# A change to a kernel

A Trainium2 kernel in Tile for eight cores. Each change is traced through the code before it is run; then its result is given, and at the end why.

## The inputs

From the reference program:

~~~python
D_MODEL = 1024
BATCH = 1
SEQ = 512
DEPTH = 1
CHUNK = 64
MEM_LEN = 256
NORM_EPS = 1e-6
GN_EPS = 1e-5
LRU_W = 512
LRU_BLOCKS = 8
LRU_BW = LRU_W // LRU_BLOCKS
CONV_W = 4
LRU_C = 8.0
CA_HEADS = 8
CA_HD = 64
CA_PREV = 8
CA_BAND = (CA_PREV + 1) * CHUNK
REL_CLIP = 128
RET_HEADS = 8
RET_HD = 64
RET_VD = 64
DIFF_HEADS = 4
DIFF_HD = 64
DIFF_VD = 2 * DIFF_HD
Q_BLOCK = 128
MX_HEADS = 4
MX_HD = 128
N_GROUPS = 4
EXP_PER_GROUP = 8
N_EXPERTS = N_GROUPS * EXP_PER_GROUP
TOP_K = 2
D_EXPERT = 512
MOE_BLOCK = 256
N_BRANCH = 4
BRANCH_W = 512
SPLIT_WIDTHS = (
    LRU_W, LRU_W,
    CA_HEADS * CA_HD, CA_HEADS * CA_HD, CA_HEADS * CA_HD,
    RET_HEADS * RET_HD, RET_HEADS * RET_HD, RET_HEADS * RET_VD, RET_HEADS * RET_VD,
    DIFF_HEADS * 2 * DIFF_HD, DIFF_HEADS * 2 * DIFF_HD, DIFF_HEADS * DIFF_VD,
    N_BRANCH * D_MODEL,
)
IN_COLS = sum(SPLIT_WIDTHS)
kernel_name = "hybrid_lru_chunkattn_retention_diffattn_hmoe"
~~~

The reference program's inputs, by name, type and shape, before any split over the cores:

~~~text
x: bfloat16 [1, 512, 1024]
mem: bfloat16 [1, 256, 1024]
norm_mix: bfloat16 [1, 1024]
w_in: bfloat16 [1, 1024, 10240]
conv_w: bfloat16 [1, 4, 512]
conv_b: bfloat16 [1, 512]
lru_wa: bfloat16 [1, 8, 64, 64]
lru_ba: bfloat16 [1, 512]
lru_wx: bfloat16 [1, 8, 64, 64]
lru_bx: bfloat16 [1, 512]
lru_lambda: bfloat16 [1, 512]
ca_rel_bias: bfloat16 [1, 8, 257]
diff_lambda: bfloat16 [1, 4, 64]
diff_subln: bfloat16 [1, 128]
w_branch: bfloat16 [1, 4, 512, 1024]
w_out: bfloat16 [1, 1024, 1024]
norm_mem: bfloat16 [1, 1024]
mem_norm: bfloat16 [1024]
w_mq: bfloat16 [1, 1024, 512]
w_mk: bfloat16 [1, 1024, 512]
w_mv: bfloat16 [1, 1024, 512]
w_mo: bfloat16 [1, 512, 1024]
norm_ffn: bfloat16 [1, 1024]
w_group: bfloat16 [1, 1024, 4]
b_group: bfloat16 [1, 4]
w_router: bfloat16 [1, 1024, 32]
b_router: bfloat16 [1, 32]
w1: bfloat16 [1, 32, 1024, 512]
w3: bfloat16 [1, 32, 1024, 512]
w2: bfloat16 [1, 32, 512, 1024]
final_norm: bfloat16 [1024]
~~~

## The kernel

This version passes the check below. Parts that the changes do not touch are left out, as marked.

~~~python
import numpy as np
import ml_dtypes
import concourse.bass as bass
from concourse import mybir
BF = mybir.dt.bfloat16
FH = mybir.dt.float16
F32 = mybir.dt.float32
U32 = mybir.dt.uint32
ALU = mybir.AluOpType
ACT = mybir.ActivationFunctionType
AX = mybir.AxisListType
ALLC = ("core_a", "core_b", "hbm")
GROUPS = [list(range(8))]
NEG = -1.0e30
CAP = 72
NXB = (512 - 1) // CAP
def input_shard_spec():
    return {
        "conv_w": (None, None, ALLC),
        "conv_b": (None, ALLC),
        "lru_wa": (None, ALLC, None, None),
        "lru_ba": (None, ALLC),
# ... lines 23 to 45 left out
    dec = np.where(q2 >= k, q2 - k, 1.0e6).astype(np.float32)
    slopes = 2.0 ** (-8.0 * np.arange(1, 5) / 4)
    logg = np.log(1.0 - 2.0 ** (-5.0 - np.arange(8)))
    pc = np.zeros((8, 128, 2), np.float32)
# ... lines 50 to 54 left out
def kernel(tc, ins, outs):
    nc = tc.nc
    cb_d, dec_d, pc_d = _consts(nc)
    V, S, G, PE = nc.vector, nc.scalar, nc.gpsimd, nc.tensor
    mm = PE.matmul
    def stt(out, in0, scalar, in1, op0, op1, **kw):
        return V.scalar_tensor_tensor(out, in0, scalar, in1, op0, op1, **kw)
    with tc.sbuf_pool(name="base", bufs=1) as base, \
         tc.sbuf_pool(name="arena", bufs=1) as ar, \
         tc.psum_pool(name="ps", bufs=6) as pp:
        def ps(shape, dt=F32):
            return pp.tile(shape, dt, tag="ps", bufs=6, name="ps")
        def warm(n):
            pw = ps([128, 512])
            for _ in range(n):
                mm(pw[:], wz[:, 0:128], wz[:])
        def T(shape, dt, name):
            return base.tile(shape, dt, name=name)
        KB = 1024
        class Region:
            def __init__(self, start, size):
                self.start, self.end, self.cur = start, start + size, start
            def __call__(self, shape, dt, name, bufs=1, tag=None):
                n = int(np.prod(shape[1:])) * mybir.dt.size(dt)
                n = (n + 31) // 32 * 32
                o = self.cur
                self.cur += n * bufs
                assert self.cur <= self.end, (name, self.cur, self.end)
                return ar.tile(shape, dt, name=name, tag=tag or name, bufs=bufs, offset=o)
        RB = Region(0, 64 * KB)
# ... lines 85 to 91 left out
        mo = None
        def load_expert(reg, e, a=None):
            a = a or reg([128, 8, 512], BF, f"w1_{e}")
            b = reg([128, 8, 512], BF, f"w3_{e}")
            c = reg([128, 4, 1024], BF, f"w2_{e}")
            nc.sync.dma_start(out=a[:], in_=ins["w1"][0, e].rearrange("(k p) n -> p k n", p=128))
            nc.sync.dma_start(out=b[:], in_=ins["w3"][0, e].rearrange("(k p) n -> p k n", p=128))
            nc.sync.dma_start(out=c[:], in_=ins["w2"][0, e].rearrange("(k p) n -> p k n", p=128))
            ew[e] = (a, b, c)
        cb = T([128, 1152], BF, "cb")
        ident, jrev, abase = cb[:, 0:128], cb[:, 128:256], cb[:, 256:768]
        tri, blk, ones = cb[:, 768:896], cb[:, 896:1024], cb[:, 1024:1152]
        identh = T([128, 128], FH, "identh")
# ... lines 105 to 108 left out
        prm = T([128, 48], F32, "prm")
        pc = T([128, 2], F32, "pc")
# ... lines 111 to 121 left out
        lg = T([128, 40], F32, "lg")
        thr = T([128, 16], F32, "thr")
        it32 = T([128, 96], F32, "it32")
        sy = T([128, 8, 3, 64], FH, "sy")
        sg = T([128, 8, 4, 64], FH, "sg")
        skv = T([128, 256], FH, "skv")
        ry = T([128, 8, 3, 64], FH, "ry")
        rg = T([128, 8, 4, 64], FH, "rg")
        rkv = T([128, 8, 256], FH, "rkv")
        G_MEM, G_FFN, G_FIN = 0, 8, 16
        CB, CS = 64 * KB, 100 * KB
        if True:
            RX = Region(CB, 16 * KB)
            R1 = Region(CB + 16 * KB, CS - 16 * KB)
            RL = Region(CB, 16 * KB)
            Q = R1
            ET = mybir.EngineType
# ... lines 139 to 191 left out
            frd = nc.dram_tensor("frow_d", [640], BF)
            off = dict(ax=0, ag=512, bq=1024, bk=1536, bv=2048, cq=2560, ck=3072, cv=3584, cg=4096, dq=4608, dk=5120, dv=5632, g=6144)
            def wsl(start, n):
                return ins["w_in"][0, :, bass.ds(start, n)].rearrange("(k p) n -> p k n", p=128)
# ... lines 196 to 202 left out
            def load2(wt, lo, hi):
                nc.sync.dma_start(out=wt[:, :, 0:64], in_=wsl(pid * 64 + off[lo], 64))
                nc.sync.dma_start(out=wt[:, :, 64:128], in_=wsl(pid * 64 + off[hi], 64))
# ... lines 206 to 214 left out
            def rstd_pow(out, ssum, n, eps):
                t = base.tile(list(ssum.shape), F32, tag="rsm", bufs=4, name="rsm")
                V.tensor_scalar(t[:], ssum, 1.0 / n, eps, ALU.mult, ALU.add)
                G.tensor_tensor(out, t[:], mh[0:ssum.shape[0], 0:ssum.shape[1]], ALU.pow)
# ... lines 219 to 275 left out
            def proj(wt):
                p = ps([128, 512])
                for k in range(8):
                    mm(p[:], wt[:, k], hT[:, k], start=(k == 0), stop=(k == 7))
                return p
            islope = Q([128, 128], BF, "islope")
            dcw = Q([128, 4, 128], FH, "dcw")
            vv = Q([128, 4, 256], FH, "vv")
            def s8(ap):
                return ap.rearrange("p (s c) -> p s c", s=8)
            p = proj(w3t)
# ... lines 287 to 291 left out
            def params():
                pt = ps([128, 48], BF)
                PE.transpose(pt[:], prow[:], ident[0:48, 0:48])
                V.tensor_copy(prm[:], pt[:])
                V.tensor_scalar(lr[hi64, 6:8], prm[hi64, 30:32], 0.5, None, ALU.mult)
                for j in range(4):
                    V.tensor_scalar(dcw[:, j], ident, prm[:, 25 + j:26 + j], None, ALU.mult)
                V.tensor_scalar(sub8[:], prm[:, 24:25], 0.8, None, ALU.mult)
            nsp = lr[hi64, 5:6]
            sp_ = Q([128, 8], F32, "sp_")
            def lc(i):
                return sp_[hi64, i:i + 1]
            def f_sp0():
                stt(lc(0), lamc[hi64], -1.0, lamc[hi64], ALU.mult, ALU.min)
                S.activation(lc(1), lc(0), ACT.Exp)
                V.tensor_scalar(lr[hi64, 3:4], lamc[hi64], -1.0, 0.0, ALU.mult, ALU.max)
            def f_sp1():
                V.tensor_scalar(lc(2), lc(1), 2.0, None, ALU.add)
                V.reciprocal(lc(3), lc(2))
                stt(lc(4), lc(1), 2.0, lc(3), ALU.mult, ALU.mult)
                S.activation(lc(5), lc(4), ACT.Exp)
                V.tensor_scalar(lc(6), lc(1), 1.0, None, ALU.add)
            def f_sp2():
                V.tensor_tensor(lc(2), lc(6), lc(5), ALU.add)
                V.tensor_tensor(lc(0), lc(6), lc(5), ALU.subtract)
                V.reciprocal(lc(3), lc(2))
                V.tensor_tensor(lc(0), lc(0), lc(3), ALU.mult)
                stt(lc(4), lc(0), 2.0, lc(4), ALU.mult, ALU.add)
            def f_sp3():
                V.tensor_tensor(lr[hi64, 4:5], lc(4), lr[hi64, 3:4], ALU.add)
                V.tensor_scalar(nsp, lr[hi64, 4:5], -4.0, None, ALU.mult)
            def f_p1():
                p = proj(w1t)
                S.copy(xr[hi64, 3:515], p[hi64])
                V.tensor_copy(cq[0:64], p[0:64])
            cgt = Q([128, 4, 64], F32, "cgt")
            cgs = Q([128, 4, 64], F32, "cgs")
            def f_v(t):
                p = ps([128, 320])
                for k in range(8):
                    mm(p[:], hT[:, k, 128 * t:128 * t + 128], wvt[:, k], start=(k == 0), stop=(k == 7))
                if t % 2 == 0:
                    S.copy(vv[:, t], p[:, 0:256])
                else:
                    V.tensor_copy(vv[:, t], p[:, 0:256])
                S.activation(cgt[:, t], p[:, 256:320], ACT.Tanh, scale=0.5)
                stt(cgs[:, t], cgt[:, t], 1.0, p[:, 256:320], ALU.add, ALU.mult)
            def f_conv():
                p = ps([128, 512])
                for j in range(4):
                    mm(p[:], dcw[:, j], xr[:, j:j + 512], start=(j == 0), stop=(j == 3))
                S.activation(xc[hi64], p[hi64], ACT.Identity, bias=prm[hi64, 29:30])
# ... lines 344 to 348 left out
            def f_lru1():
                pr, pi = ps([128, 512]), ps([128, 512])
                mm(pr[:], wlr[:, 0], xc[:])
                mm(pi[:], wlr[:, 1], xc[:])
                S.activation(tr[hi64], pr[hi64], ACT.Tanh, bias=lr[hi64, 6:7], scale=0.5)
                S.activation(ti[hi64], pi[hi64], ACT.Tanh, bias=lr[hi64, 7:8], scale=0.5)
            def f_lru2():
                S.activation(av[hi64], tr[hi64], ACT.Exp, bias=nsp, scale=nsp)
                S.activation(tt_[hi64], tr[hi64], ACT.Tanh, bias=nsp, scale=nsp)
                S.activation(tr[hi64], av[hi64], ACT.Square)
                stt(cv[hi64], ti[hi64], 1.0, xc[hi64], ALU.add, ALU.mult)
            def f_lru3():
                stt(tt_[hi64], tr[hi64], 1.0, tt_[hi64], ALU.add, ALU.mult)
            def f_lru4():
                S.activation(tr[hi64], tt_[hi64], ACT.Sqrt, scale=-0.25)
            def f_lru5():
                V.tensor_tensor(cv2[hi64], cv[hi64], tr[hi64], ALU.mult)
                V.tensor_tensor_scan(hs[hi64], av[hi64], cv2[hi64], 0.0, ALU.mult, ALU.add)
                stt(sy[hi64, :, 0, :], s8(hs[hi64]), 0.5, s8(g1[hi64]), ALU.mult, ALU.mult)
            def f_p2():
                p = proj(w2t)
                V.tensor_copy(xg[hi64], p[hi64])
                S.mul(ck[0:64], p[0:64], 0.125)
                G.tensor_tensor(g1[hi64], xg[hi64], xg[hi64], ALU.mult)
                G.tensor_scalar(g2[hi64], g1[hi64], 0.044715, 1.0, ALU.mult, ALU.add)
                G.tensor_tensor(g1[hi64], g2[hi64], xg[hi64], ALU.mult)
            def f_gelu():
                S.activation(g2[hi64], g1[hi64], ACT.Tanh, scale=0.7978845608028654)
                stt(g1[hi64], g2[hi64], 1.0, xg[hi64], ALU.add, ALU.mult)
            def f_gate(j):
                p = ps([128, 512])
                for k in range(8):
                    mm(p[:], wgt[:, k, 128 * j:128 * j + 128], hT[:, k], start=(k == 0), stop=(k == 7))
                S.activation(sg[:, :, j, :], s8(p[:]), ACT.Tanh, scale=0.5)
# ... lines 383 to 388 left out
            def A1(n):
                w, i = tiles[n]
                nk = 128 * (i + 1)
                if i == 3:
                    pos[w] = pp.tile([128, 512], F32, tag="ac", bufs=2, name="ac")
                qt, bl, br = (bq, jrev, brev[:]) if w == 0 else (dq, islope[:], abase)
                sp = ps([128, 512])
                mm(sp[:, 0:nk], qt[:, 128 * i:128 * i + 128], bdk[:, 0:nk], start=True, stop=False)
                mm(sp[:, 0:nk], bl, br[:, 512 - nk:512], start=False, stop=True)
                V.tensor_reduce(sts[n][:, 0:1], sp[:, 0:nk], axis=AX.X, op=ALU.max, negate=True)
                S.activation(pes[n % 3][:, 0:nk], sp[:, 0:nk], ACT.Exp, bias=sts[n][:, 0:1], accum_out=sts[n][:, 1:2])
            def A2(n):
                nk = 128 * (tiles[n][1] + 1)
                V.reciprocal(sts[n][:, 2:3], sts[n][:, 1:2])
                V.tensor_scalar(pns[n % 3][:, 0:nk], pes[n % 3][:, 0:nk], sts[n][:, 2:3], None, ALU.mult)
            def B(n):
                w, i = tiles[n]
                nk = 128 * (i + 1)
                ptp = ps([128, 512], FH)
                for kb in range(i + 1):
                    PE.transpose(ptp[:, 128 * kb:128 * kb + 128], pns[n % 3][:, 128 * kb:128 * kb + 128], identh[:])
                if n in (0, 3, 4):
                    S.copy(pTs[n % 3][:, 0:nk], ptp[:, 0:nk])
                else:
                    V.tensor_copy(pTs[n % 3][:, 0:nk], ptp[:, 0:nk])
            def C(n):
                w, i = tiles[n]
                for kb in range(i + 1):
                    lv = vv[:, kb, 0:128] if w == 0 else vv[:, kb, 128:256]
                    mm(pos[w][:, 128 * i:128 * i + 128], lv, pTs[n % 3][:, 128 * kb:128 * kb + 128], start=(kb == 0), stop=(kb == i))
                if i == 0:
                    if w == 0:
                        V.tensor_copy(sy[0:64, :, 0, :], s8(pos[w][0:64]))
                    else:
                        S.copy(sy[:, :, 2, :], s8(pos[w][:]))
            sd = Q([128, 4, 512], FH, "sd")
            dtab = dec
            on0 = Q([128, 4, 64], F32, "on0")
            on = Q([128, 4, 2, 64], FH, "on")
            def f_ret1(kb):
                nq = 512 - 128 * kb
                sp = ps([128, 512])
                mm(sp[:, 0:nq], ck[:, 128 * kb:128 * kb + 128], cq[:, 128 * kb:512])
                V.tensor_tensor(sd[:, kb, 0:nq], sp[:, 0:nq], dtab[:, 0:nq], ALU.mult)
            def f_ret2():
                po = ps([128, 4, 64])
                for i in range(4):
                    for kb in range(i + 1):
                        mm(po[:, i], sd[:, kb, 128 * (i - kb):128 * (i - kb) + 128], vv[:, kb, 64:128], start=(kb == 0), stop=(kb == i))
                bs = Q([128, 4, 6], F32, "bs")
                ba = Q([128, 4, 2], F32, "ba")
                for i in range(4):
                    V.bn_stats(bs[:, i], po[:, i])
                for i in range(4):
                    V.bn_aggr(ba[:, i], bs[:, i])
                rc = Q([128, 4], F32, "rc")
                rct = Q([128, 4], F32, "rct")
                V.tensor_scalar(rct[:], ba[:, :, 1], 1e-5, None, ALU.add)
                G.tensor_tensor(rc[:], rct[:], mh[:, 0:4], ALU.pow)
                return po, ba, rc
            def f_ret2b(po, ba, rc):
                for i in range(4):
                    V.tensor_scalar(on0[:, i], po[:, i], ba[:, i, 0:1], rc[:, i:i + 1], ALU.subtract, ALU.mult)
                for d in range(2):
                    stt(on[:, :, d], on0[:], 0.5, cgs[:], ALU.mult, ALU.mult)
            def f_ret3():
                ptp = ps([128, 512], FH)
                for i in range(4):
                    PE.transpose(ptp[:, 128 * i:128 * i + 128], on[:, i].rearrange("p a b -> p (a b)"), identh[:])
                S.copy(sy[:, :, 1, :], s8(ptp[:]))
            msm = Q([128, 2], F32, "msm")
            mT = Q([128, 8, 128], FH, "mT")
            memn = memt[:].bitcast(FH)
            mmf = Q([128, 8], F32, "mmf")
            def f_mem1():
                S.activation(mT[:].rearrange("p a b -> p (a b)"), memt[:], ACT.Square, accum_out=msm[:, 0:1])
                rstd_pow(msm[:, 1:2], msm[:, 0:1], 1024.0, 1e-6)
                V.tensor_copy(mmf[:], mmem[:])
            def f_mem2a():
                V.tensor_scalar(memn, memt[:], msm[:, 1:2], None, ALU.mult)
            def f_mem2b():
                for kh in range(2):
                    pt = ps([128, 4, 128], FH)
                    for k4 in range(4):
                        PE.transpose(pt[:, k4], memn.rearrange("p (c k) -> p k c", k=8)[:, 4 * kh + k4], identh[:])
                    V.tensor_tensor(mT[:, 4 * kh:4 * kh + 4], pt[:], mmf[:, 4 * kh:4 * kh + 4].unsqueeze(2).to_broadcast([128, 4, 128]), ALU.mult)
            def f_mem3():
                pk = ps([128, 2, 128])
                for k in range(8):
                    mm(pk[:, 0], wmk[:, k], mT[:, k], start=(k == 0), stop=(k == 7))
                for k in range(8):
                    mm(pk[:, 1], mT[:, k], wmv[:, k], start=(k == 0), stop=(k == 7))
                S.copy(skv[:].rearrange("p (a b) -> p a b", a=2), pk[:])
            def f_x():
                pt = ps([128, 8, 64], BF)
                for k in range(8):
                    PE.transpose(pt[:, k], xmy[:, 128 * k:128 * k + 128], ident[0:64, 0:64])
                S.copy(xT[:], pt[:])
                V.tensor_scalar(id2[:], ident, 2.0, None, ALU.mult)
            dl = Q([128, 8], F32, "dl")
            dlt = Q([128, 64], F32, "dlt")
            def f_dlam1():
                for i in range(2):
                    stt(dlt[:], dlam[:, 2 * i], 1.0, dlam[:, 2 * i + 1], ALU.mult, ALU.mult, accum_out=dl[:, i:i + 1])
                S.activation(dl[:, 2:4], dl[:, 0:2], ACT.Exp)
            def f_dlam2():
                V.tensor_sub(dl[:, 4:5], dl[:, 3:4], dl[:, 2:3])
                V.tensor_scalar(nlam[:], dl[:, 4:5], 0.2, None, ALU.subtract)
# ... lines 497 to 503 left out
            f_p2(); C(0); B(1); f_lru1()
            V.memset(brev[hi64, 448:512], NEG)
            A1(4); A2(3); f_lru2()
            f_gate(0); f_mem2a(); C(1); B(2)
            A1(5); A2(4)
            f_gelu(); f_lru3(); f_lru4()
            S.activation(dtab[:], dec[:], ACT.Exp, scale=pc[:, 1:2])
            C(2); B(3); f_mem2b()
            A1(6); A2(5)
            f_ret1(0); f_ret1(1); f_mem3(); C(3); B(4); f_ret1(2); f_ret1(3); f_dlam1()
            A1(7); A2(6)
            r2 = f_ret2(); f_lru5(); f_x(); C(4); B(5)
            f_gate(1); f_ret2b(*r2); f_dlam2(); A2(7); C(5); B(6); B(7)
            f_ret3(); C(6); C(7)
        ms.__exit__(None, None, None)
        with tc.collective(replica_groups=GROUPS, shared_outs=[ry[:], rg[:], rkv[:]], sems=3) as cc:
            s1, s2, s3 = cc.sems
            cc.remote_dma_broadcast_einops(ry[:], sy[:], remote_sem=s3, rearrange="R p S j c -> S p R j c")
            f_gate(2)
            f_gate(3)
            S.copy(wmo[0:1, 0, 0:1], ident[0:1, 0:1])
            V.memset(lg[:], NEG)
            G.iota(thr[:], pattern=[[CAP, 16]], base=CAP, channel_multiplier=0, allow_small_or_imprecise_dtypes=True)
            G.iota(it32[:], pattern=[[1, 96]], base=0, channel_multiplier=0, allow_small_or_imprecise_dtypes=True)
            wmqh = wmq[:].bitcast(FH)
            for k in range(8):
                V.tensor_scalar(wmqh[:, k], wmq[:, k], prm[:, G_MEM + k:G_MEM + k + 1], None, ALU.mult)
            cc.remote_dma_broadcast_einops(rkv[:], skv[:], remote_sem=s1, repeat="R p c -> S p R c")
            cc.remote_dma_broadcast_einops(rg[:], sg[:], remote_sem=s2, rearrange="R p S j c -> S p R j c")
            cc.wait_inc(s3, 16, acquire=[ry[:]])
            nc.sync.dma_start(out=wmo[:], in_=ins["w_mo"][0].rearrange("(k p) n -> p k n", p=128))
            load_expert(lambda sh, dt, nm: T(sh, dt, nm), 0)
            R2 = Region(CB, CS)
            Q = R2
            load_expert(R2, 1)
            E2 = Region(R2.cur, 24 * KB)
            R2.cur += 24 * KB
            E3 = Region(0, 24 * KB)
            def fl(t):
                return t[:].rearrange("p a b -> p (a b)")
            def gk(b):
                return rg[:, 2 * b:2 * b + 2].rearrange("p r j c -> p (r j c)")
# ... lines 546 to 555 left out
            def ab(d):
                ds_ = slice(128 * d, 128 * d + 128)
                for r in range(8):
                    mm(pb[:, d], wab[0:64, r, ds_], ry[0:64, r, 0, :], start=(r == 0), stop=(r == 7))
                    mm(pa[:, d], wab[hi64, r, ds_], ry[hi64, r, 0, :], start=(r == 0), stop=(r == 7))
# ... lines 561 to 566 left out
            rstd_pow(sv[:], pss[:], 128.0, 1e-5)
            cc.wait_inc(s1, 16, acquire=[rkv[:]])
            cc.wait_inc(s2, 16, acquire=[rg[:]])
            for d in range(6):
                ab(d)
            rd = Q([64, 4, 64], F32, "rd")
            V.tensor_tensor(rd[:], ident[0:64, 0:64].unsqueeze(1).to_broadcast([64, 4, 64]), sv[:].unsqueeze(2).to_broadcast([64, 4, 64]), ALU.mult)
        if True:
# ... lines 575 to 583 left out
            po = [pp.tile([128, 4, 64], F32, tag="ac", bufs=2, name="ac") for _ in range(2)]
# ... lines 585 to 592 left out
            mg = Q([128, 8, 64], FH, "mg")
            V.tensor_add(fl(mg), m[1][:], m[2][:])
            x1h = Q([128, 8, 64], FH, "x1h")
            x1 = Q([128, 8, 64], F32, "x1")
            x1l = Q([128, 8, 64], FH, "x1l")
            sq1 = Q([128, 8, 64], BF, "sq1")
            for d in range(8):
# ... lines 600 to 609 left out
            def gain(col):
                return prm[:, col:col + 8].unsqueeze(2).to_broadcast([128, 8, 64])
            def norm_sums(sq):
                pn_ = ps([128, 1])
                for hh in range(2):
                    for d in range(8):
                        mm(pn_[64 * hh:64 * hh + 64, :], sq[:, d], ones[:, 0:1], start=(d == 0), stop=(d == 7))
                return pn_
# ... lines 618 to 632 left out
            px = [pp.tile([128, 4, 64], F32, tag="ac", bufs=2, name="ac") for _ in range(2)]
# ... lines 634 to 658 left out
            for d in range(8):
# ... lines 660 to 662 left out
                for k in range(4):
                    mm(pz, wmo[:, k, 128 * d:128 * d + 128], om[:, k], start=False, stop=(k == 3))
            def gainh(col, hh):
                return prm[:, col + 4 * hh:col + 4 * hh + 4].unsqueeze(2).to_broadcast([128, 4, 64])
            for hh in range(2):
# ... lines 668 to 686 left out
            for hh in range(2):
                for d in range(8):
                    mm(plg[64 * hh:64 * hh + 64], xh[:, d], wrt[:, d], start=(d == 0), stop=False)
                for d in range(8):
                    mm(plg[64 * hh:64 * hh + 64], xl[:, d], wrt[:, d], start=False, stop=(d == 7))
            rT = Q([128, 8, 512], FH, "rT")
            rW = Q([128, 8, 4], F32, "rW")
            stt(lg[:, 0:4], plg[:, 0:4], r2[:], brt[:, 0:4], ALU.mult, ALU.add)
            stt(lg[:, 8:40], plg[:, 4:36], r2[:], brt[:, 4:36], ALU.mult, ALU.add)
            gm = Q([128, 8], F32, "gm")
            gi = Q([128, 8], U32, "gi")
# ... lines 698 to 710 left out
            ei = Q([128, 8], U32, "ei")
            elf = el[:].rearrange("p g e -> p (g e)")
            V.max(em[:], elf)
            wv = Q([128, 6], F32, "wv")
            V.tensor_sub(wv[:, 0:1], em[:, 1:2], em[:, 0:1])
            S.activation(wv[:, 1:2], wv[:, 0:1], ACT.Exp)
            S.activation(junk[:, 0:1], junk[:, 1:2], ACT.Silu)
            V.max_index(ei[:], em[:], elf)
            eif = Q([128, 2], F32, "eif")
            V.tensor_copy(eif[:], ei[:, 0:2])
            stt(wv[:, 2:3], wv[:, 1:2], 1.0, ng[:, 1:2], ALU.add, ALU.mult)
            V.reciprocal(wv[:, 3:4], wv[:, 2:3])
            V.tensor_tensor(wv[:, 4:5], wv[:, 3:4], wv[:, 1:2], ALU.mult)
            sW = Q([128, 32], F32, "sW")
# ... lines 725 to 730 left out
            load_expert(E2, 2, w1_2)
            load_expert(E3, 3)
            warm(10)
            with tc.collective(replica_groups=GROUPS, shared_outs=[rT[:], rW[:]], sems=2) as cc:
                s1, s2 = cc.sems
                cc.remote_dma_broadcast_einops(rT[:], tS[:], remote_sem=s1, repeat="R p f -> S p R f")
                cc.remote_dma_broadcast_einops(rW[:], sW[:].rearrange("p (s g) -> p s g", s=8), remote_sem=s2, rearrange="R p S g -> S p R g")
                cc.wait_inc(s1, 16, acquire=[rT[:]])
                cc.wait_inc(s2, 16, acquire=[rW[:]])
            Q = Region(24 * KB, 32 * KB)
            R3 = Region(CB, 24 * KB)
            R4 = Region(CB + 24 * KB, 24 * KB)
            ovf = Region(56 * KB, 8 * KB)([128, 8, 8, 64], FH, "ovf")
            for d in range(8):
                S.copy(ovf[:, d].rearrange("p s c -> p (s c)"), wz[:])
            msk = Q([128, 8, 4], BF, "msk")
            V.tensor_scalar(msk[:], rW[:], 0.0, None, ALU.is_gt)
            ppos = ps([128, 8, 4])
            mm(ppos[:], tri, msk[:], start=True, stop=False)
            pcnt = ps([128, 4])
            for r in range(8):
                mm(pcnt[:], blk, msk[:, r], start=(r == 0), stop=(r == 7))
            for r in range(7):
                mm(ppos[:, r + 1:8], blk, msk[:, r].unsqueeze(1).to_broadcast([128, 7 - r, 4]), start=False, stop=(r == 6))
            slot = Q([128, 32], F32, "slot")
            stt(slot[:], ppos[:].rearrange("p a b -> p (a b)"), 1.0, msk[:].rearrange("p a b -> p (a b)"), ALU.add, ALU.mult)
            slot1 = Q([128, 32], F32, "slot1")
            V.tensor_scalar(slot1[:], slot[:], 1.0, None, ALU.subtract)
            ith = Q([128, CAP], FH, "ith")
            V.tensor_copy(ith[:], it32[:, 0:CAP])
            oh = Q([128, 8, 4, CAP], FH, "oh")
            xe = Q([128, 8, 4 * CAP], FH, "xe")
            def gather():
                acc = [ps([128, 4 * CAP]) for _ in range(6)] + [pp.tile([128, 4 * CAP], F32, tag="ac", bufs=2, name="ac") for _ in range(2)]
                for r in range(8):
                    for e in range(4):
                        V.tensor_scalar(oh[:, r, e], ith[:], slot1[:, 4 * r + e:4 * r + e + 1], None, ALU.is_equal)
                    for d in range(4):
                        mm(acc[2 * d][:], rT[0:64, r, 128 * d:128 * d + 128], oh[0:64, r].rearrange("p e c -> p (e c)"), start=(r == 0), stop=(r == 7))
                        mm(acc[2 * d + 1][:], rT[hi64, r, 128 * d:128 * d + 128], oh[hi64, r].rearrange("p e c -> p (e c)"), start=(r == 0), stop=(r == 7))
                for d in range(4):
                    S.copy(xe[:, d], acc[2 * d][:])
                    V.tensor_copy(xe[:, 4 + d], acc[2 * d + 1][:])
            rWh = Q([128, 8, 4], FH, "rWh")
            V.tensor_copy(rWh[:], rW[:])
            cmx = Q([128, 1], F32, "cmx")
            cge = Q([128, 16], F32, "cge")
            nxf = Q([128, 1], F32, "nxf")
            nxi = Q([128, 1], mybir.dt.int32, "nxi")
            V.tensor_reduce(cmx[:], pcnt[:], axis=AX.X, op=ALU.max)
            V.tensor_scalar(cge[:, 0:NXB], thr[:, 0:NXB], cmx[:], None, ALU.is_lt)
            V.reduce_sum(nxf[:], cge[:, 0:NXB], axis=AX.X)
            V.tensor_copy(nxi[:], nxf[:])
            gather()
            nx = nc.values_load(nxi[0:1, 0:1], min_val=0, max_val=NXB)
            ot = Q([CAP, 4, 512], FH, "ot")
            wsl_ = Q([CAP, 4], F32, "wsl")
            ye = Q([CAP, 4, 1024], FH, "ye")
            sls = [Q([128, 4, CAP], F32, f"sl{i}") for i in range(2)]
            hds = [Q([128, 4, CAP], FH, f"hd{i}") for i in range(2)]
            def f_ot(e, ot=ot):
                pt = ps([CAP, 512], FH)
                for r in range(8):
                    PE.transpose(pt[:, 64 * r:64 * r + 64], oh[0:64, r, e], identh[0:64, 0:64])
                S.copy(ot[:, e], pt[:])
            def f_wsl(wsl_=wsl_):
                pws = ps([CAP, 4])
                for e in range(4):
                    for r in range(8):
                        mm(pws[:, e:e + 1], oh[0:64, r, e], rWh[0:64, r, e:e + 1], start=(r == 0), stop=(r == 7))
                V.tensor_copy(wsl_[:], pws[:])
            def f_hu(e):
                w1e, w3e, w2e = ew[e]
                ph_, pu = ps([128, 4, CAP]), ps([128, 4, CAP])
                cs = slice(e * CAP, e * CAP + CAP)
                for pz, wz_ in ((ph_, w1e), (pu, w3e)):
                    for f in range(4):
                        for k in (0, 4, 1, 5, 2, 6, 3, 7):
                            mm(pz[:, f], wz_[:, k, 128 * f:128 * f + 128], xe[:, k, cs], start=(k == 0), stop=(k == 7))
                S.activation(sls[e % 2][:], ph_[:], ACT.Silu)
                V.tensor_tensor(hds[e % 2][:], sls[e % 2][:], pu[:], ALU.mult)
            def f_w2(e, ye=ye, wsl_=wsl_):
                w1e, w3e, w2e = ew[e]
                for n in range(2):
                    py = ps([CAP, 512])
                    for f in range(4):
                        mm(py[:], hds[e % 2][:, f], w2e[:, f, 512 * n:512 * n + 512], start=(f == 0), stop=(f == 3))
                    if n == 0:
                        S.activation(ye[:, e, 0:512], py[:], ACT.Copy, scale=wsl_[:, e:e + 1])
                    else:
                        V.tensor_scalar(ye[:, e, 512:1024], py[:], wsl_[:, e:e + 1], None, ALU.mult)
# ... lines 822 to 832 left out
            f_w2(2)
            f_w2(3)
            mo.__exit__(None, None, None)
            R5 = Region(CB + 48 * KB, 16 * KB)
            ot2 = R5([CAP, 4, 512], FH, "ot2")
            ye2 = R5([CAP, 4, 1024], FH, "ye2")
            wsl2 = R5([CAP, 4], F32, "wsl2")
            with tc.If(nx > 0):
                with tc.For_i(0, nx, 1):
                    V.tensor_scalar(slot1[:], slot1[:], float(CAP), None, ALU.subtract)
                    gather()
                    f_wsl(wsl2)
                    for e in range(4):
# ... lines 846 to 855 left out
            R6 = Region(0, 24 * KB)
            szs = [R6([128, 8, 4, 64], FH, f"sz{i}") for i in range(2)]
            rzs = [R3([128, 8, 4, 64], FH, f"rz{i}") for i in range(2)]
            x3 = R3([128, 8, 64], F32, "x3")
            sq3 = R3([128, 8, 64], BF, "sq3")
            xf = R3([128, 8, 64], FH, "xf")
            with tc.collective(replica_groups=GROUPS, shared_outs=[rzs[0][:], rzs[1][:]], sems=2) as cc:
                for hh in range(2):
                    for d4 in range(4):
                        d = 4 * hh + d4
                        p = ps([128, 512])
                        for e in range(4):
                            mm(p[:], ye[:, e, 128 * d:128 * d + 128], ot[:, e], start=(e == 0), stop=(e == 3))
                        V.tensor_tensor(szs[hh][:, :, d4, :], p[:].rearrange("p (s c) -> p s c", s=8), ovf[:, d], ALU.add)
                    cc.remote_dma_broadcast_einops(rzs[hh][:], szs[hh][:], remote_sem=cc.sems[hh], rearrange="R p S d c -> S p R d c")
                for hh in range(2):
                    cc.wait_inc(cc.sems[hh], 16, acquire=[rzs[hh][:]])
            for hh in range(2):
                h4 = slice(4 * hh, 4 * hh + 4)
                p = ps([128, 256])
                for r in range(8):
                    mm(p[:], identh[:], rzs[hh][:, r].rearrange("p d c -> p (d c)"), start=(r == 0), stop=(r == 7))
                V.tensor_tensor(x3[:, h4], p[:].rearrange("p (d c) -> p d c", d=4), x2[:, h4], ALU.add)
                S.activation(sq3[:, h4], x3[:, h4], ACT.Square)
                V.tensor_tensor(xf[:, h4], x3[:, h4], gainh(G_FIN, hh), ALU.mult)
            Q = R4
            pn3 = norm_sums(sq3)
            r3 = Q([128, 1], F32, "n3r")
            rstd_pow(r3[:], pn3[:], 1024.0, 1e-6)
            ptf = ps([128, 4, 128], FH)
            for dd in range(4):
                for hh in range(2):
                    PE.transpose(ptf[64 * hh:64 * hh + 64, dd], xf[:, 4 * hh + dd], identh[:])
            fSs = [Q([128, 256], BF, f"fS{i}") for i in range(2)]
            rFs = [Q([128, 8, 256], BF, f"rF{i}") for i in range(2)]
            S.activation(fSs[0][:], ptf[:, 0:2].rearrange("p a b -> p (a b)"), ACT.Copy, scale=r3[:])
            V.tensor_scalar(fSs[1][:], ptf[:, 2:4].rearrange("p a b -> p (a b)"), r3[:], None, ALU.mult)
            with tc.collective(replica_groups=GROUPS, shared_outs=[rFs[0][:], rFs[1][:]], sems=2) as cc:
                for i in range(2):
                    cc.remote_dma_broadcast_einops(rFs[i][:], fSs[i][:], remote_sem=cc.sems[i], repeat="R p f -> S p R f")
                for i in range(2):
                    cc.wait_inc(cc.sems[i], 16, acquire=[rFs[i][:]])
            ov = outs[0][0].rearrange("(r p) (h q f) -> h q p r f", p=64, h=2, q=2)
            for i in range(2):
                for h in range(2):
                    eng = nc.sync if h == 0 else nc.scalar
                    eng.dma_start(out=ov[h, i], in_=rFs[i][64 * h:64 * h + 64])
        mo.__exit__(None, None, None)
~~~

## The check

Each version is built for the chip and then run in the instruction-level simulator with its race detector on. The run must end, and the outputs must be finite and agree with the reference within bounds. A version can fail by a data race, a semaphore race, a deadlock, NaN or inf, wrong values, a read of memory that it has not written, or a refusal by the build. The simulator fills memory that was never written with NaN and refuses most reads of bytes that still belong to an earlier tile. Tile gives a tile its slot at its first write; tiles of one tag take their slots in the order in which the code first writes them, while other ready work may be reordered; a deadlock over slots is found when the kernel is built.

## Change 1, to the kernel above

~~~diff
--- before.py
+++ after.py
@@ -122,6 +122,7 @@
         lg = T([128, 40], F32, "lg")
         thr = T([128, 16], F32, "thr")
         it32 = T([128, 96], F32, "it32")
+        ith = T([128, CAP], FH, "ith")
         sy = T([128, 8, 3, 64], FH, "sy")
         sg = T([128, 8, 4, 64], FH, "sg")
         skv = T([128, 256], FH, "skv")
@@ -363,7 +364,9 @@
                 S.activation(tr[hi64], tt_[hi64], ACT.Sqrt, scale=-0.25)
             def f_lru5():
                 V.tensor_tensor(cv2[hi64], cv[hi64], tr[hi64], ALU.mult)
+            def f_lru6():
                 V.tensor_tensor_scan(hs[hi64], av[hi64], cv2[hi64], 0.0, ALU.mult, ALU.add)
+            def f_lru7():
                 stt(sy[hi64, :, 0, :], s8(hs[hi64]), 0.5, s8(g1[hi64]), ALU.mult, ALU.mult)
             def f_p2():
                 p = proj(w2t)
@@ -407,7 +410,7 @@
                 ptp = ps([128, 512], FH)
                 for kb in range(i + 1):
                     PE.transpose(ptp[:, 128 * kb:128 * kb + 128], pns[n % 3][:, 128 * kb:128 * kb + 128], identh[:])
-                if n in (0, 3, 4):
+                if n in (0, 4, 5, 6):
                     S.copy(pTs[n % 3][:, 0:nk], ptp[:, 0:nk])
                 else:
                     V.tensor_copy(pTs[n % 3][:, 0:nk], ptp[:, 0:nk])
@@ -418,7 +421,7 @@
                     mm(pos[w][:, 128 * i:128 * i + 128], lv, pTs[n % 3][:, 128 * kb:128 * kb + 128], start=(kb == 0), stop=(kb == i))
                 if i == 0:
                     if w == 0:
-                        V.tensor_copy(sy[0:64, :, 0, :], s8(pos[w][0:64]))
+                        S.copy(sy[0:64, :, 0, :], s8(pos[w][0:64]))
                     else:
                         S.copy(sy[:, :, 2, :], s8(pos[w][:]))
             sd = Q([128, 4, 512], FH, "sd")
@@ -455,7 +458,7 @@
                 ptp = ps([128, 512], FH)
                 for i in range(4):
                     PE.transpose(ptp[:, 128 * i:128 * i + 128], on[:, i].rearrange("p a b -> p (a b)"), identh[:])
-                S.copy(sy[:, :, 1, :], s8(ptp[:]))
+                V.tensor_copy(sy[:, :, 1, :], s8(ptp[:]))
             msm = Q([128, 2], F32, "msm")
             mT = Q([128, 8, 128], FH, "mT")
             memn = memt[:].bitcast(FH)
@@ -504,27 +507,27 @@
             f_p2(); C(0); B(1); f_lru1()
             V.memset(brev[hi64, 448:512], NEG)
             A1(4); A2(3); f_lru2()
+            S.activation(dtab[:], dec[:], ACT.Exp, scale=pc[:, 1:2])
             f_gate(0); f_mem2a(); C(1); B(2)
             A1(5); A2(4)
             f_gelu(); f_lru3(); f_lru4()
-            S.activation(dtab[:], dec[:], ACT.Exp, scale=pc[:, 1:2])
-            C(2); B(3); f_mem2b()
+            C(2); B(3); f_ret1(0); f_ret1(1); f_mem2b()
             A1(6); A2(5)
-            f_ret1(0); f_ret1(1); f_mem3(); C(3); B(4); f_ret1(2); f_ret1(3); f_dlam1()
+            f_gate(1); C(3); B(4); f_ret1(2); f_ret1(3); f_lru5(); f_mem3()
             A1(7); A2(6)
-            r2 = f_ret2(); f_lru5(); f_x(); C(4); B(5)
-            f_gate(1); f_ret2b(*r2); f_dlam2(); A2(7); C(5); B(6); B(7)
-            f_ret3(); C(6); C(7)
+            r2 = f_ret2(); f_dlam1(); C(4); f_lru6(); f_x(); B(5)
+            f_gate(2); A2(7); f_ret2b(*r2); C(5); B(6); B(7)
+            f_ret3(); C(6); C(7); f_lru7(); f_dlam2()
         ms.__exit__(None, None, None)
         with tc.collective(replica_groups=GROUPS, shared_outs=[ry[:], rg[:], rkv[:]], sems=3) as cc:
             s1, s2, s3 = cc.sems
             cc.remote_dma_broadcast_einops(ry[:], sy[:], remote_sem=s3, rearrange="R p S j c -> S p R j c")
-            f_gate(2)
             f_gate(3)
             S.copy(wmo[0:1, 0, 0:1], ident[0:1, 0:1])
             V.memset(lg[:], NEG)
             G.iota(thr[:], pattern=[[CAP, 16]], base=CAP, channel_multiplier=0, allow_small_or_imprecise_dtypes=True)
             G.iota(it32[:], pattern=[[1, 96]], base=0, channel_multiplier=0, allow_small_or_imprecise_dtypes=True)
+            V.tensor_scalar(ith[:], it32[:, 0:CAP], 1.0, None, ALU.add)
             wmqh = wmq[:].bitcast(FH)
             for k in range(8):
                 V.tensor_scalar(wmqh[:, k], wmq[:, k], prm[:, G_MEM + k:G_MEM + k + 1], None, ALU.mult)
@@ -533,11 +536,11 @@
             cc.wait_inc(s3, 16, acquire=[ry[:]])
             nc.sync.dma_start(out=wmo[:], in_=ins["w_mo"][0].rearrange("(k p) n -> p k n", p=128))
             load_expert(lambda sh, dt, nm: T(sh, dt, nm), 0)
-            R2 = Region(CB, CS)
-            Q = R2
-            load_expert(R2, 1)
-            E2 = Region(R2.cur, 24 * KB)
-            R2.cur += 24 * KB
+            RE = Region(CB, 16 * KB)
+            E2 = Region(CB + 40 * KB, 24 * KB)
+            R2 = Region(CB + 64 * KB, 27 * KB)
+            Q = RE
+            load_expert(Region(CB + 16 * KB, 24 * KB), 1)
             E3 = Region(0, 24 * KB)
             def fl(t):
                 return t[:].rearrange("p a b -> p (a b)")
@@ -593,6 +596,7 @@
             mg = Q([128, 8, 64], FH, "mg")
             V.tensor_add(fl(mg), m[1][:], m[2][:])
             x1h = Q([128, 8, 64], FH, "x1h")
+            Q = R2
             x1 = Q([128, 8, 64], F32, "x1")
             x1l = Q([128, 8, 64], FH, "x1l")
             sq1 = Q([128, 8, 64], BF, "sq1")
@@ -691,6 +695,7 @@
                     mm(plg[64 * hh:64 * hh + 64], xl[:, d], wrt[:, d], start=False, stop=(d == 7))
             rT = Q([128, 8, 512], FH, "rT")
             rW = Q([128, 8, 4], F32, "rW")
+            rM = Q([128, 8, 4], BF, "rM")
             stt(lg[:, 0:4], plg[:, 0:4], r2[:], brt[:, 0:4], ALU.mult, ALU.add)
             stt(lg[:, 8:40], plg[:, 4:36], r2[:], brt[:, 4:36], ALU.mult, ALU.add)
             gm = Q([128, 8], F32, "gm")
@@ -711,13 +716,17 @@
             ei = Q([128, 8], U32, "ei")
             elf = el[:].rearrange("p g e -> p (g e)")
             V.max(em[:], elf)
+            V.max_index(ei[:], em[:], elf)
             wv = Q([128, 6], F32, "wv")
             V.tensor_sub(wv[:, 0:1], em[:, 1:2], em[:, 0:1])
             S.activation(wv[:, 1:2], wv[:, 0:1], ACT.Exp)
             S.activation(junk[:, 0:1], junk[:, 1:2], ACT.Silu)
-            V.max_index(ei[:], em[:], elf)
             eif = Q([128, 2], F32, "eif")
             V.tensor_copy(eif[:], ei[:, 0:2])
+            sM = Q([128, 32], BF, "sM")
+            sM1 = Q([128, 32], F32, "sM1")
+            V.tensor_scalar(sM1[:], it32[:, 0:32], eif[:, 0:1], None, ALU.is_equal)
+            stt(sM[:], it32[:, 0:32], eif[:, 1:2], sM1[:], ALU.is_equal, ALU.add)
             stt(wv[:, 2:3], wv[:, 1:2], 1.0, ng[:, 1:2], ALU.add, ALU.mult)
             V.reciprocal(wv[:, 3:4], wv[:, 2:3])
             V.tensor_tensor(wv[:, 4:5], wv[:, 3:4], wv[:, 1:2], ALU.mult)
@@ -731,20 +740,21 @@
             load_expert(E2, 2, w1_2)
             load_expert(E3, 3)
             warm(10)
-            with tc.collective(replica_groups=GROUPS, shared_outs=[rT[:], rW[:]], sems=2) as cc:
-                s1, s2 = cc.sems
+            with tc.collective(replica_groups=GROUPS, shared_outs=[rT[:], rM[:], rW[:]], sems=3) as cc:
+                s1, s2, s3 = cc.sems
                 cc.remote_dma_broadcast_einops(rT[:], tS[:], remote_sem=s1, repeat="R p f -> S p R f")
-                cc.remote_dma_broadcast_einops(rW[:], sW[:].rearrange("p (s g) -> p s g", s=8), remote_sem=s2, rearrange="R p S g -> S p R g")
+                cc.remote_dma_broadcast_einops(rM[:], sM[:].rearrange("p (s g) -> p s g", s=8), remote_sem=s2, rearrange="R p S g -> S p R g")
+                cc.remote_dma_broadcast_einops(rW[:], sW[:].rearrange("p (s g) -> p s g", s=8), remote_sem=s3, rearrange="R p S g -> S p R g")
+                cc.wait_inc(s2, 16, acquire=[rM[:]])
                 cc.wait_inc(s1, 16, acquire=[rT[:]])
-                cc.wait_inc(s2, 16, acquire=[rW[:]])
+                cc.wait_inc(s3, 16, acquire=[rW[:]])
             Q = Region(24 * KB, 32 * KB)
-            R3 = Region(CB, 24 * KB)
-            R4 = Region(CB + 24 * KB, 24 * KB)
+            R3 = Region(CB + 16 * KB, 24 * KB)
+            R4 = Region(CB + 40 * KB, 24 * KB)
             ovf = Region(56 * KB, 8 * KB)([128, 8, 8, 64], FH, "ovf")
             for d in range(8):
                 S.copy(ovf[:, d].rearrange("p s c -> p (s c)"), wz[:])
-            msk = Q([128, 8, 4], BF, "msk")
-            V.tensor_scalar(msk[:], rW[:], 0.0, None, ALU.is_gt)
+            msk = rM
             ppos = ps([128, 8, 4])
             mm(ppos[:], tri, msk[:], start=True, stop=False)
             pcnt = ps([128, 4])
@@ -754,23 +764,20 @@
                 mm(ppos[:, r + 1:8], blk, msk[:, r].unsqueeze(1).to_broadcast([128, 7 - r, 4]), start=False, stop=(r == 6))
             slot = Q([128, 32], F32, "slot")
             stt(slot[:], ppos[:].rearrange("p a b -> p (a b)"), 1.0, msk[:].rearrange("p a b -> p (a b)"), ALU.add, ALU.mult)
-            slot1 = Q([128, 32], F32, "slot1")
-            V.tensor_scalar(slot1[:], slot[:], 1.0, None, ALU.subtract)
-            ith = Q([128, CAP], FH, "ith")
-            V.tensor_copy(ith[:], it32[:, 0:CAP])
             oh = Q([128, 8, 4, CAP], FH, "oh")
             xe = Q([128, 8, 4 * CAP], FH, "xe")
             def gather():
                 acc = [ps([128, 4 * CAP]) for _ in range(6)] + [pp.tile([128, 4 * CAP], F32, tag="ac", bufs=2, name="ac") for _ in range(2)]
                 for r in range(8):
                     for e in range(4):
-                        V.tensor_scalar(oh[:, r, e], ith[:], slot1[:, 4 * r + e:4 * r + e + 1], None, ALU.is_equal)
+                        V.tensor_scalar(oh[:, r, e], ith[:], slot[:, 4 * r + e:4 * r + e + 1], None, ALU.is_equal)
                     for d in range(4):
                         mm(acc[2 * d][:], rT[0:64, r, 128 * d:128 * d + 128], oh[0:64, r].rearrange("p e c -> p (e c)"), start=(r == 0), stop=(r == 7))
                         mm(acc[2 * d + 1][:], rT[hi64, r, 128 * d:128 * d + 128], oh[hi64, r].rearrange("p e c -> p (e c)"), start=(r == 0), stop=(r == 7))
                 for d in range(4):
                     S.copy(xe[:, d], acc[2 * d][:])
                     V.tensor_copy(xe[:, 4 + d], acc[2 * d + 1][:])
+            gather()
             rWh = Q([128, 8, 4], FH, "rWh")
             V.tensor_copy(rWh[:], rW[:])
             cmx = Q([128, 1], F32, "cmx")
@@ -781,7 +788,6 @@
             V.tensor_scalar(cge[:, 0:NXB], thr[:, 0:NXB], cmx[:], None, ALU.is_lt)
             V.reduce_sum(nxf[:], cge[:, 0:NXB], axis=AX.X)
             V.tensor_copy(nxi[:], nxf[:])
-            gather()
             nx = nc.values_load(nxi[0:1, 0:1], min_val=0, max_val=NXB)
             ot = Q([CAP, 4, 512], FH, "ot")
             wsl_ = Q([CAP, 4], F32, "wsl")
@@ -833,13 +839,13 @@
             f_w2(2)
             f_w2(3)
             mo.__exit__(None, None, None)
-            R5 = Region(CB + 48 * KB, 16 * KB)
+            R5 = Region(CB, 16 * KB)
             ot2 = R5([CAP, 4, 512], FH, "ot2")
             ye2 = R5([CAP, 4, 1024], FH, "ye2")
             wsl2 = R5([CAP, 4], F32, "wsl2")
             with tc.If(nx > 0):
                 with tc.For_i(0, nx, 1):
-                    V.tensor_scalar(slot1[:], slot1[:], float(CAP), None, ALU.subtract)
+                    V.tensor_scalar(slot[:], slot[:], float(CAP), None, ALU.subtract)
                     gather()
                     f_wsl(wsl2)
                     for e in range(4):
@@ -856,48 +862,56 @@
             R6 = Region(0, 24 * KB)
             szs = [R6([128, 8, 4, 64], FH, f"sz{i}") for i in range(2)]
             rzs = [R3([128, 8, 4, 64], FH, f"rz{i}") for i in range(2)]
-            x3 = R3([128, 8, 64], F32, "x3")
-            sq3 = R3([128, 8, 64], BF, "sq3")
-            xf = R3([128, 8, 64], FH, "xf")
-            with tc.collective(replica_groups=GROUPS, shared_outs=[rzs[0][:], rzs[1][:]], sems=2) as cc:
-                for hh in range(2):
-                    for d4 in range(4):
-                        d = 4 * hh + d4
+            x3s = [R3([128, 4, 64], F32, f"x3{i}") for i in range(2)]
+            sq3s = [R3([128, 4, 64], BF, f"sq3{i}") for i in range(2)]
+            xfs = [R3([128, 4, 64], FH, f"xf{i}") for i in range(2)]
+            fSs = [R3([128, 256], FH, f"fS{i}") for i in range(2)]
+            r3 = R3([128, 1], F32, "n3r")
+            rFs = [R4([128, 8, 256], FH, f"rF{i}") for i in range(2)]
+            rR = R4([128, 8, 1], F32, "rR")
+            oF = R4([128, 8, 512], BF, "oF")
+            parts = [(0, 1, 4, 5), (2, 3, 6, 7)]
+            def hqj(ap, q):
+                return ap.rearrange("p (h q j) c -> p h q j c", h=2, q=2)[:, :, q]
+            with tc.collective(replica_groups=GROUPS, shared_outs=[rzs[0][:], rzs[1][:], rFs[0][:], rFs[1][:], rR[:]], sems=5) as cc:
+                for q in range(2):
+                    for i, d in enumerate(parts[q]):
                         p = ps([128, 512])
                         for e in range(4):
                             mm(p[:], ye[:, e, 128 * d:128 * d + 128], ot[:, e], start=(e == 0), stop=(e == 3))
-                        V.tensor_tensor(szs[hh][:, :, d4, :], p[:].rearrange("p (s c) -> p s c", s=8), ovf[:, d], ALU.add)
-                    cc.remote_dma_broadcast_einops(rzs[hh][:], szs[hh][:], remote_sem=cc.sems[hh], rearrange="R p S d c -> S p R d c")
+                        V.tensor_tensor(szs[q][:, :, i, :], p[:].rearrange("p (s c) -> p s c", s=8), ovf[:, d], ALU.add)
+                    cc.remote_dma_broadcast_einops(rzs[q][:], szs[q][:], remote_sem=cc.sems[q], rearrange="R p S d c -> S p R d c")
+                for q in range(2):
+                    cc.wait_inc(cc.sems[q], 16, acquire=[rzs[q][:]])
+                    p = ps([128, 256])
+                    for r in range(8):
+                        mm(p[:], identh[:], rzs[q][:, r].rearrange("p d c -> p (d c)"), start=(r == 0), stop=(r == 7))
+                    V.tensor_tensor(x3s[q][:].rearrange("p (h j) c -> p h j c", h=2), p[:].rearrange("p (h j c) -> p h j c", h=2, j=2), hqj(x2[:], q), ALU.add)
+                    V.tensor_tensor(xfs[q][:].rearrange("p (h j) c -> p h j c", h=2), x3s[q][:].rearrange("p (h j) c -> p h j c", h=2),
+                                    prm[:, G_FIN:G_FIN + 8].rearrange("p (h q j) -> p h q j", h=2, q=2)[:, :, q].unsqueeze(3).to_broadcast([128, 2, 2, 64]), ALU.mult)
+                    S.activation(sq3s[q][:], x3s[q][:], ACT.Square)
+                    ptf = ps([128, 2, 128], FH)
+                    for j in range(2):
+                        for h in range(2):
+                            PE.transpose(ptf[64 * h:64 * h + 64, j], xfs[q][:, 2 * h + j], identh[:])
+                    V.tensor_copy(fSs[q][:], ptf[:].rearrange("p a b -> p (a b)"))
+                    cc.remote_dma_broadcast_einops(rFs[q][:], fSs[q][:], remote_sem=cc.sems[2 + q], repeat="R p f -> S p R f")
+                pn3 = ps([128, 1])
                 for hh in range(2):
-                    cc.wait_inc(cc.sems[hh], 16, acquire=[rzs[hh][:]])
-            for hh in range(2):
-                h4 = slice(4 * hh, 4 * hh + 4)
-                p = ps([128, 256])
-                for r in range(8):
-                    mm(p[:], identh[:], rzs[hh][:, r].rearrange("p d c -> p (d c)"), start=(r == 0), stop=(r == 7))
-                V.tensor_tensor(x3[:, h4], p[:].rearrange("p (d c) -> p d c", d=4), x2[:, h4], ALU.add)
-                S.activation(sq3[:, h4], x3[:, h4], ACT.Square)
-                V.tensor_tensor(xf[:, h4], x3[:, h4], gainh(G_FIN, hh), ALU.mult)
-            Q = R4
-            pn3 = norm_sums(sq3)
-            r3 = Q([128, 1], F32, "n3r")
-            rstd_pow(r3[:], pn3[:], 1024.0, 1e-6)
-            ptf = ps([128, 4, 128], FH)
-            for dd in range(4):
-                for hh in range(2):
-                    PE.transpose(ptf[64 * hh:64 * hh + 64, dd], xf[:, 4 * hh + dd], identh[:])
-            fSs = [Q([128, 256], BF, f"fS{i}") for i in range(2)]
-            rFs = [Q([128, 8, 256], BF, f"rF{i}") for i in range(2)]
-            S.activation(fSs[0][:], ptf[:, 0:2].rearrange("p a b -> p (a b)"), ACT.Copy, scale=r3[:])
-            V.tensor_scalar(fSs[1][:], ptf[:, 2:4].rearrange("p a b -> p (a b)"), r3[:], None, ALU.mult)
-            with tc.collective(replica_groups=GROUPS, shared_outs=[rFs[0][:], rFs[1][:]], sems=2) as cc:
-                for i in range(2):
-                    cc.remote_dma_broadcast_einops(rFs[i][:], fSs[i][:], remote_sem=cc.sems[i], repeat="R p f -> S p R f")
-                for i in range(2):
-                    cc.wait_inc(cc.sems[i], 16, acquire=[rFs[i][:]])
-            ov = outs[0][0].rearrange("(r p) (h q f) -> h q p r f", p=64, h=2, q=2)
-            for i in range(2):
+                    for q in range(2):
+                        for i in range(4):
+                            mm(pn3[64 * hh:64 * hh + 64, :], sq3s[q][:, i], ones[:, 0:1], start=(q == 0 and i == 0), stop=(q == 1 and i == 3))
+                rstd_pow(r3[:], pn3[:], 1024.0, 1e-6)
+                cc.remote_dma_broadcast_einops(rR[:], r3[:], remote_sem=cc.sems[4], repeat="R p f -> S p R f")
+                cc.wait_inc(cc.sems[2], 16, acquire=[rFs[0][:]])
+                cc.wait_inc(cc.sems[3], 16, acquire=[rFs[1][:]])
+                cc.wait_inc(cc.sems[4], 16, acquire=[rR[:]])
+            ov = outs[0][0].rearrange("(r p) (h f) -> h p r f", p=64, h=2)
+            for c in range(2):
+                for r in range(4 * c, 4 * c + 4):
+                    V.tensor_scalar(oF[:, r, 0:256], rFs[0][:, r], rR[:, r], None, ALU.mult)
+                    S.activation(oF[:, r, 256:512], rFs[1][:, r], ACT.Copy, scale=rR[:, r])
                 for h in range(2):
                     eng = nc.sync if h == 0 else nc.scalar
-                    eng.dma_start(out=ov[h, i], in_=rFs[i][64 * h:64 * h + 64])
+                    eng.dma_start(out=ov[h, :, 4 * c:4 * c + 4], in_=oF[64 * h:64 * h + 64, 4 * c:4 * c + 4])
         mo.__exit__(None, None, None)
~~~

### Trace

1. Hunks in order.
 - `ith`: base tile [128,72] fp16.
 - `f_lru5` is split into 5/6/7 (`hs`, `sy[hi64,:,0,:]`).
 - `B` and `C` copies and `f_ret3` swap between ACT and VectorE.
 - Phase-1 order: `dtab` Exp, `f_ret1`, `f_gate(1)`, `f_gate(2)`, `f_mem3`, `f_dlam*`, `f_x` move.
 - First collective: `f_gate(2)` is gone; `ith` is built from `it32`.
 - Arena: `RE` CB..+16K, expert 1 at +16..40K, `E2` at +40..64K, `R2` at +64..91K; `Q = R2` from `x1`.
 - Routing: `rM`, `sM`, `sM1`; `V.max_index` earlier; second collective has three sems.
 - `msk = rM`; `slot1` is dropped; `gather()` sits before the `pcnt` reduction.
 - `R3`, `R4`, `R5` offsets move; the loop decrements `slot`.
 - Tail: one collective with five sems, split by `parts`; unscaled fp16 rows are sent, `r3` is sent as `rR`, scaling goes into `oF`.

2. Phase 1, calls. Is anything lost? Gates: 0, 1, 2 before the collective and `f_gate(3)` inside it, ahead of the `rg` send of `sg`. `f_mem2a`, `f_mem2b`, `f_mem3` stay in order, and `skv` is written before the `rkv` send. `f_lru5`, `f_lru6`, `f_lru7` appear once each, with `f_gelu`, `f_lru3`, `f_lru4` ahead. `f_lru7` comes before `cc.remote_dma_broadcast_einops(ry[:], sy[:], ...)`. `f_dlam1` precedes `f_dlam2`. `f_ret1(0..3)` all precede `f_ret2`.

3. Is `dtab` ready for `f_ret1(0)`? `dtab = dec`, and its in-place Exp now stands before `f_gate(0)`, ahead of every `f_ret1`. `cq` comes from `f_p1` (its call is in left-out lines) and `ck` from `f_p2`, which opens the visible list.

4. Rotating buffers modulo 3. `pns[1]`: `A2(4)`, `B(4)`, then `A2(7)`, `B(7)`. `pns[0]`: `B(3)` precedes `A2(6)`, and `B(6)` follows. `pTs[1]`: `C(4)` comes before `B(7)`; `pTs[0]`: `C(3)` comes before `B(6)`. These are the values each reader needs.

5. PSUM slots around `f_ret2`. `po` is held from `f_ret2` to `f_ret2b`. Between them come `f_x` (1), `B(5)` (1) and `f_gate(2)` (1); `C(4)` uses tag `ac`. Four of six slots at most are needed at once, and each of the other three has its own copy out.

6. Engine swaps. `S.copy(sy[0:64, :, 0, :], ...)` and `V.tensor_copy(sy[:, :, 1, :], s8(ptp[:]))` read PSUM and write SBUF. The PSUM page of the Trainium skill allows both engines to read any dtype there, so the fp16 reads are legal.

7. One-hot arithmetic. Formerly `ith` = 0..71 against `slot - 1`; now `ith` = 1..72 against `slot`. An unselected token has slot 0 and matches nothing. Position 0 has slot 1, column 0; position 71 has slot 72, column 71. In the overflow loop `slot` drops by 72: position 72 has slot 73, then 1. Unselected entries become -72. All values are exact in fp16. `it32` is written by `G.iota` and `ith` by `V.tensor_scalar` before any gather. No use of `slot1` remains in the printed lines.

8. Mask. `sM1` = (it32 == eif0); `sM` = (it32 == eif1) + sM1. Two distinct indices give 0/1 values, exact in bf16. `eif` is copied from `ei`, which `V.max_index` writes after `V.max(em[:], elf)`. `sM` spans 128 partitions, as `rM` does. The old mask was `rW > 0`; `sW` is built in lines partly left out, but a column is an expert in both, through the same `"p (s g)"` split. `msk[:]` is bf16 beside bf16 `tri` and `blk`, so the matmuls are legal. Waits: s2 for `rM`, s1 for `rT`, s3 for `rW`, one send each, so no wait can be met by another tile's increments.

9. `gather()` before the reduction: can slots lock? `pcnt` holds one `ps` slot; `gather` writes six `ps` and two `ac` tiles. `ppos` frees after the `slot` stt. acc[0] to acc[4] take five slots; acc[5] must wait for `pcnt`. Its release needs `V.tensor_reduce(cmx[:], pcnt[:], ...)`, now later in the code.

10. Is that a cycle? The reduction depends only on the finished `pcnt` matmuls and on `cmx`, an arena tile with its own tag. VectorE runs the 32 one-hot writes into `oh`, which need no PSUM slot; then `V.tensor_copy(xe[:, 4 + d], ...)` is not ready. The reduction is ready and may be ordered ahead of those copies, and it is not a `ps` first write, so the tag order does not bind it. The slot frees, acc[5] starts, and the matmuls go on. It would be a deadlock only if VectorE work kept code order, and the stated rule lets ready work move. Inside the loop `pcnt` is already gone.

11. Arena. Expert 1 takes 24576 B in its own region. `R5`: 4096 + 8192 + 32 = 12320 of 16384, over `RE`, whose printed tiles (`rd`, `mg`, `x1h`) belong to the early phase. `rT`, `rW` and `rM`, which the loop's `gather` and mask need, lie in `R2`, outside `R3`, `R4` and `R5`. `R3`: 8192 + 2048 + 1024 + 1024 + 1024 + 32 = 13344 of 24576. `R4`: 8192 + 32 + 8192 = 16416 of 24576. The fill of `RE` (16K) and `R2` (27K) depends on left-out lines and cannot be formed.

12. Remote writes over old weights. `rzs` covers expert 1 and `rFs`/`rR` cover expert 2, whose last readers are `f_w2` and the overflow loop, both before the collective. All five tiles are in `shared_outs`, so peers are held on their readiness. The new early readiness of `rFs` does not overlap `szs` (Region 0), `x2` or `R3`.

13. Tail order. Both `rzs` sends precede both `rzs` waits. Then q=0 and q=1 each compute and send `rFs[q]`; `rR` is sent; only then come waits 2, 3, 4. Every core sends before waiting for the same stage, so no circular wait is written. Each semaphore has one stream and one wait for 16.

14. Tail indices. `parts[0]` = (0,1,4,5), `parts[1]` = (2,3,6,7): i = 2h + j holds d = 4h + 2q + j. `hqj(x2[:], q)` picks the same d; the gain does likewise. The transpose takes `xfs[q][:, 2 * h + j]` to rows 64h.., column block j. Output column is 512h + 256q + 128j + f. `oF` puts q=0 at 0:256 and q=1 at 256:512, and `ov` is `(h f)`. For r = 0, 3, 7, rows are 64r + p on both sides. DMA shapes are [64,4,512] each.

15. Operand legality. The gain operand has steps (4, 1, 0) over (2, 2, 64): three free dims, fitting the three 3-D patterns the DVE scalar-operand page of the Trainium skill names. The `x3s` add has one PSUM input. `rR[:, r]` is [128,1] fp32, a legal scale on both engines.

16. Norm. `pn3` halves start at q=0,i=0 and stop at q=1,i=3: eight blocks each. The halves lie in different quadrants, so one half's start flag does not clear the other's bits. `r3` repeats per token in both halves, so row 64h + p of `rR[:, r]` scales the right token. Applying it after the fp16 transpose and exchange gives the same product up to rounding, since `xf` was already fp16.

17. Weighing. No fault follows from the printed lines. The riskiest new access is acc[5]'s first write while `pcnt` is live; the line that closes it is `V.tensor_reduce(cmx[:], pcnt[:], axis=AX.X, op=ALU.max)`, ready and free to move. What remains is the unseen fill of `RE` and `R2`, and that reordering. The forecast is a pass, with a slot deadlock as the next likeliest result.

Verdict before the run: it passes the check (chance of passing: 73 in 100).

### Result

The version deadlocked.

~~~text
concourse.bass_interp.DeadlockException: Deadlock detected!
Tile rz0_2587 (needed by I-2602, InstRemoteDMABroadcastHostgenTriggerAnt from kernel.py::876) is waiting for a slot of tag 'rz0' (without tag= or offset=, a tile's tag is its name) of pool 'arena' (bufs=1); live tiles on the bytes of that tag's free slots: w1_1_811.
Tile rz1_2588 (needed by I-2602, InstRemoteDMABroadcastHostgenTriggerAnt from kernel.py::876) is waiting for a slot of tag 'rz1' (without tag= or offset=, a tile's tag is its name) of pool 'arena' (bufs=1); live tiles on the bytes of that tag's free slots: w1_1_811.
Tile rF0_2598 (needed by I-2602, InstRemoteDMABroadcastHostgenTriggerAnt from kernel.py::876) is waiting for a slot of tag 'rF0' (without tag= or offset=, a tile's tag is its name) of pool 'arena' (bufs=1); live tiles on the bytes of that tag's free slots: w1_2_1411.
Tile rF1_2599 (needed by I-2602, InstRemoteDMABroadcastHostgenTriggerAnt from kernel.py::876) is waiting for a slot of tag 'rF1' (without tag= or offset=, a tile's tag is its name) of pool 'arena' (bufs=1); live tiles on the bytes of that tag's free slots: w1_2_1411.
Tile rR_2600 (needed by I-2602, InstRemoteDMABroadcastHostgenTriggerAnt from kernel.py::876) is waiting for a slot of tag 'rR' (without tag= or offset=, a tile's tag is its name) of pool 'arena' (bufs=1); live tiles on the bytes of that tag's free slots: w3_2_1413.
Tile ps_1479 (needed by I-1491, InstMatmult from kernel.py::776) is waiting for a slot of tag 'ps' (without tag= or offset=, a tile's tag is its name) of pool 'ps' (bufs=6); all of that tag's slots are held by ps_1454, ps_1474, ps_1475, ps_1476, ps_1477, ps_1478.
If the tiles on a line above must be live at the same time, raise bufs= for their tag or give some of them another tag.
If tiles on the same bytes must be live at the same time, give one of them other bytes, for example with offset= or a larger ring window.
[cut]
~~~

## Trying a fix

Step 9 found it: `ps_1479` is acc[5], `ps_1454` is `pcnt`, and `ps_1474` to `ps_1478` are acc[0] to acc[4]. Step 10's escape failed, likely because `mo` keeps code order. Reducing `pcnt` before `gather()` supplies the slot; the arena lines merely follow.

~~~diff
--- before.py
+++ after.py
@@ -778,12 +778,12 @@
                     S.copy(xe[:, d], acc[2 * d][:])
                     V.tensor_copy(xe[:, 4 + d], acc[2 * d + 1][:])
+            cmx = Q([128, 1], F32, "cmx")
+            V.tensor_reduce(cmx[:], pcnt[:], axis=AX.X, op=ALU.max)
             gather()
             rWh = Q([128, 8, 4], FH, "rWh")
             V.tensor_copy(rWh[:], rW[:])
-            cmx = Q([128, 1], F32, "cmx")
             cge = Q([128, 16], F32, "cge")
             nxf = Q([128, 1], F32, "nxf")
             nxi = Q([128, 1], mybir.dt.int32, "nxi")
-            V.tensor_reduce(cmx[:], pcnt[:], axis=AX.X, op=ALU.max)
             V.tensor_scalar(cge[:, 0:NXB], thr[:, 0:NXB], cmx[:], None, ALU.is_lt)
             V.reduce_sum(nxf[:], cge[:, 0:NXB], axis=AX.X)
~~~

`ppos` ends at the `slot` operation and `pcnt` at the reduction, both now ahead of `gather()`, so all six slots can become free even in strict code order. The region keeps its total; only the offsets of `cmx` and `rWh` change. The loop has no live `pcnt`. The remaining risk is a fault in the merged tail collective that the build never reached, such as an ordering or race fault, so a pass is likely but not certain. Chance of passing: 80 in 100.

The patched version passed the check.

The pass confirms that reading `pcnt` before `gather()` removes the deadlock in the check; the patched version was not run on a chip. It cures the fault and keeps the rest of the change. The try's words on `mo` guess at left-out lines, and no run tested them; the printed messages do not show why the reduction was not pulled forward.

## Why change 1 failed

The deciding rule is a count in written order. A call that must hold six tiles of a tag with six slots at once can count on its slots only when every earlier tile of that tag has its last reader written ahead of it, if that reader's engine keeps code order and has work in the call that needs those slots. It comes from how Tile hands out slots: a first write waits for a free slot, and where an engine keeps code order, a later reader on it is not pulled forward past work that waits. Before the change the reduction stood ahead of `gather()`.

On a chip. The build stops while the instructions are being ordered, so no program exists and nothing reaches a chip.

The trace in hindsight. Step 10 dismissed the cycle with "The reduction is ready and may be ordered ahead of those copies". That passed over the case that step 10 itself names, VectorE work that keeps code order. The stated rule says that other ready work may be reordered; it does not say that the builder will find an order that frees a slot.

Step 17 named this access as the riskiest and then closed it with the same assumption. The hunk that moved the call carried it across the one line that frees the slot.

Step 11 has a smaller slip: it says the overflow loop needs `rW` and `rM`. The printed loop lines, with the `gather()` and `f_wsl` that they call, read `slot`, `ith`, `rT`, `oh` and `rWh`, but neither `rW` nor `rM`.

To carry over. When a call that claims every slot of a PSUM tag is moved up, list the tiles of that tag still unread at its new place. Count each one as held if its last reader is written after the call on an engine that keeps code order, and do not rely on the scheduler to pull that reader forward there.
